# A change to a kernel

A Trainium2 kernel in raw Bass. Each change is traced through the code before it is run; then its result is given, and at the end why.

## The inputs

From the reference program:

~~~python
D_MODEL = 1024
BATCH = 1
SEQ = 256
DEPTH = 1
D_MIX = D_MODEL
D_MLSTM = D_MIX // 2
D_DIFF = D_MIX - D_MLSTM
ML_HEADS = 4
ML_HD = D_MLSTM // ML_HEADS
CONV_W = 4
CHUNK = 128
DA_HEADS = 4
DA_VD = D_DIFF // DA_HEADS
DA_QD = DA_VD // 2
Q_BLOCK = 128
REL_BUCKETS = 32
REL_MAX_DIST = 128
N_GROUPS = 4
EXP_PER_GROUP = 8
N_EXPERTS = N_GROUPS * EXP_PER_GROUP
TOP_K_FINE = 2
D_FF_EXP = 512
EPS = 1e-6
SUBLN_EPS = 1e-5
IN_COLS = 3 * D_MLSTM + 3 * D_DIFF
DEPTH_2 = 2
PLE_DIM = 256
D_FF = 2816
ROPE_THETA = 10000.0
RET_THETA = 10000.0
N_NORMS = 7
A_HEADS = 4
A_DK = 128
A_DV = 128
A_CHUNK = 64
B_Q_HEADS = 8
B_KV_HEADS = 2
B_HEAD_DIM = 64
B_WINDOW = 128
B_BLOCK = 128
C_HEADS = 4
C_DK = 256
C_DV = 512
C_CHUNK = 128
N_EVEN = (DEPTH_2 + 1) // 2
N_ODD = DEPTH_2 // 2
A_KW = A_HEADS * A_DK
A_VW = A_HEADS * A_DV
B_QW = B_Q_HEADS * B_HEAD_DIM
B_KW = B_KV_HEADS * B_HEAD_DIM
EVEN_IN = 2 * A_KW + 2 * A_VW + B_QW + 2 * B_KW
EVEN_OUT = A_VW + B_QW
C_KW = C_HEADS * C_DK
def setup_inputs(seed=0):
    out = dict(first_inputs(seed))
    for name, value in second_inputs(seed + 1).items():
        if name != "x":
            out[name + "_2"] = value
    return out
def setup_inputs(seed=0):
    import zlib
    import numpy as np
    out = dict(_drawn_inputs(seed))
    spreads = {}
    factors = {'b_rg': 3.401,
     'b_re': 3.521,
     'hgrn_lb_2': 6.872,
     'conv_b': 5.058,
     'm_norm_g': 3.312,
     'm_skip': 12.664,
     'da_norm_g': 2.976,
     'norm2_g': 2.815}
    for name, (base, spread) in spreads.items():
        noise = np.random.default_rng([zlib.crc32(name.encode()), seed]).standard_normal(out[name].shape)
        drawn = base * np.exp(spread * noise) if base else spread * noise
        out[name] = __import__('jax').numpy.asarray(drawn.astype(out[name].dtype))
    for name, factor in factors.items():
        out[name] = (out[name] * factor).astype(out[name].dtype)
    return out
~~~

## The kernel

This version passes the check below. Parts that the changes do not touch are left out, as marked.

~~~python
from contextlib import ExitStack
import numpy as np
import concourse.bass as bass
from concourse import mybir
ALU = mybir.AluOpType
ACT = mybir.ActivationFunctionType
F32 = mybir.dt.float32
F32R = mybir.dt.float32r
I32 = mybir.dt.int32
AX = mybir.AxisListType.X
P = 128
T = 256
NT = T // P
D = 1024
KC = D // P
# ... lines 16 to 39 left out
    return np.concatenate(parts, axis=1)
# ... lines 41 to 81 left out
def two_block_kernel(nc, a, out):
# ... lines 83 to 86 left out
    with ctx:
# ... lines 88 to 90 left out
        def sig(name):
            if name not in signals:
                signals[name] = ctx.enter_context(nc.semaphore(name))
            return signals[name]
# ... lines 95 to 104 left out
        scr = sb("scr", [P, 2048])
# ... lines 106 to 110 left out
        sm = sb("sm", [P, 176])
        nrounds_i = sb("nrounds_i", [1, 8], I32)
        acc = ctx.enter_context(nc.psum_tensor("acc", [P, 4, 512], F32))
# ... lines 114 to 116 left out
        def cst(name):
            c0, n = COLS[name]
            if name in ALWAYS_NAMES:
                return cA[:, c0:c0 + n]
            return cB[:, c0:c0 + n]
        ident = cst("ident")
        rd = ah[:, :, :].bitcast(F32)
        pF = arena[:, 0:5120]
        F_C, F_V, F_Z, F_Q, F_K = 0, 1024, 2048, 3072, 4096
# ... lines 126 to 179 left out
        rope = ((arena[:, 7168:7424], arena[:, 7680:7936], arena[:, 7168:7424], arena[:, 7424:7680]),
# ... lines 181 to 183 left out
        junk = arena[:, 4096:6144].rearrange("p (t d) -> p t d", t=NT)
        diag = arena[:, 6144:6400].rearrange("p (t n) -> p t n", t=NT)
        sg = arena[:, 0:2048].rearrange("p (t d) -> p t d", t=NT)
# ... lines 187 to 200 left out
        UB, n = {}, 0
# ... lines 202 to 217 left out
            def more(self, name, n=1):
                self.seen[name] = self.seen.get(name, 0) + n
                self.eng.wait_ge(sig(name), self.seen[name])
            def passed(self, name, n=1):
                self.seen[name] = self.seen.get(name, 0) + n
        def turned_at(c, t0=0, t1=T):
            bank = (pw[:, 0, :], pw[:, 1, :], pw[:, 2, :], pw[:, 2, :], pw[:, 3, :], pw[:, 3, :], acc[:, 1, :], acc[:, 1, :])[c]
# ... lines 225 to 230 left out
        def plain_turned(t, c):
            bank = (acc[:, c // 4, :], pw[:, c // 4, :])[t]
# ... lines 233 to 236 left out
        def _(sp):
            w = Waits(sp)
            def load(ep, u, src, it=0, shape="p k n -> p (k n)"):
# ... lines 240 to 244 left out
                dst = raw[:, slot, :].rearrange("p (k n) -> p k n", k=k)
# ... lines 246 to 253 left out
            def expert_unit(n, x, dst_slot=None, landed="m_landed"):
# ... lines 255 to 263 left out
                dst = space.rearrange("p (k n) -> p k n", k=src.shape[1])
# ... lines 265 to 341 left out
            for t in range(NT):
                for half in range(2):
                    sp.wait_ge(sig("out_ready"), 2 * t + half + 1)
                    part = slice(half * 512, (half + 1) * 512)
# ... lines 346 to 348 left out
        def _(pool):
# ... lines 350 to 416 left out
        def _(pe):
# ... lines 418 to 554 left out
            def diff_out(h):
# ... lines 556 to 562 left out
                v0, v1 = vd[:, 0, h * P:(h + 1) * P], vd[:, 1, h * P:(h + 1) * P]
# ... lines 564 to 790 left out
            pe.sem_inc(sig("b_used"), RING)
            def turn_normed(idle=(0, 14)):
                for t in range(NT):
                    keep_clock(idle[t], acc[:, 0, :] if t else pw[:, 3, :])
                    w.more("diag_ready")
                    for c in range(KC):
                        last = mm(turned_at(c, t * P, (t + 1) * P), x[:, t, c * P:(c + 1) * P], diag[:, t, :])
                        if t == NT - 1 and (c < 2 or c % 2):
                            last.then_inc(sig("turned"), 1)
            def turn_tile(t, spare):
                w.more("diag_ready")
                for c in range(KC):
                    last = mm(tile_turned(t, c, spare), x[:, t, c * P:(c + 1) * P], diag[:, t, :])
                    if c in (0, 1, 4, 7):
                        last.then_inc(sig("turned"), 1)
            def pair_tile(ep, u, t, bank, slots):
# ... lines 807 to 812 stand in the diff
                return last
            def ffn(l, n, idx):
                u0 = UB[(l, f"ffn{n}")]
                if idx == 0:
                    turn_normed((29, 0))
                    pairs_of("b", u0, 0, arriving=True).then_inc(sig("b_used"), 1)
# ... lines 819 to 827 stand in the diff
                    by_tile = idx > 0 and b == 0
                    if not by_tile:
                        pe.wait_ge(sig("ff_gate"), it * 2 + n)
                    pairs_of("b", u, 0, it=it, per=6).then_inc(sig("b_used"), 1)
                    if by_tile:
                        w.more("dve_for_pe", 2)
                        for c in range(2):
                            for t in range(NT):
                                turned = pe.transpose(acc[:, 0, c * T + t * P:c * T + (t + 1) * P], hid_rows[:, t, c * P:(c + 1) * P], ident)
                        turned.then_inc(sig("psum_for_act"), 1)
                    else:
                        pe.wait_ge(sig("ff_up"), it * 2 + n)
                    pairs_of("b", u + 1, 2, it=it, per=6).then_inc(sig("b_used"), 1)
# ... lines 841 to 853 left out
                if n == 2:
                    w.more("p_loaded", 16)
                    pe.wait_ge(sig("ff_gate"), activations(idx, FB - 1))
                    for c in range(2):
                        for t in range(NT):
                            last = pe.transpose(pw[:, 0, c * T + t * P:c * T + (t + 1) * P], pt[:, t, c * P:(c + 1) * P], ident)
                    last.then_inc(sig("psum_for_act"), 1)
# ... lines 861 to 871 stand in the diff
                    return last
                def turn_plain(t):
                    for c in range(KC):
                        last = pe.transpose(plain_turned(t, c), x[:, t, c * P:(c + 1) * P], ident)
                        if c % 4 == 3:
                            last.then_inc(sig("turned"), 1)
                w.more("act_ready")
                weighted(v0, 12, 0, pw[:, 0:2, :], True, True).then_inc(sig("psum_for_act"), 1)
                w.more("dve_for_pe")
                turn_plain(0)
                weighted(v0, 12, 1, pw[:, 2:4, :], True, True).then_inc(sig("b_used"), 1)
                w.more("dve_for_pe")
                w.more("pp_ready")
                turn_plain(1)
                w.more("act_ready", KC)
# ... lines 887 to 895 stand in the diff
                seen = [0]
                def evacuated(n):
                    if n > seen[0]:
                        w.more("proj_evac", n - seen[0])
                        seen[0] = n
                def rotated():
                    evacuated(3)
                    for c in range(4):
                        mm(acc[:, c // 2, (c % 2) * T:(c % 2 + 1) * T], cst("rot"), qb[:, c * T:(c + 1) * T])
                    for g in range(2):
                        mm(acc[:, 2, g * T:(g + 1) * T], cst(f"dup{g}"), kb)
# ... lines 907 to 934 left out
                for p in range(11):
# ... lines 936 to 945 left out
                    last.then_inc(sig("b_used"), 1)
# ... lines 947 to 974 left out
                for h in range(NH):
# ... lines 976 to 981 left out
                    v0, v1 = ia[:, 0, h * P:(h + 1) * P], ia[:, 1, h * P:(h + 1) * P]
# ... lines 983 to 986 left out
                w.more("act_ready", 2)
                o0 = UB[(0, "mix_out")]
# ... lines 989 to 992 left out
                w.more("act_ready", 4)
                last_rows("b", ((o0 + 2, 0), (o0 + 3, 2)), lambda i: None)
            def odd():
                u0 = UB[(1, "mix_in")]
# ... lines 997 to 1003 stand in the diff
                    if h >= 2:
                        w.more("pairs_used")
                    b = acc[:, h % 2, :]
                    for part, (s0, c0, n) in enumerate(((0, 0, T), (P, T, P))):
# ... lines 1008 to 1012 left out
                def attended(h):
# ... lines 1014 to 1018 left out
                    v0, v1 = vo[:, 0, h * 512:(h + 1) * 512], vo[:, 1, h * 512:(h + 1) * 512]
# ... lines 1020 to 1032 left out
                def go_unit(p, bank):
                    features("b", u0 + p, bank).then_inc(sig("b_used"), 1)
                for p in range(2, 10):
# ... lines 1036 to 1039 left out
                    pairs_of("b", u0 + p, 2 - 2 * (p % 2)).then_inc(sig("b_used"), 1)
# ... lines 1041 to 1043 left out
                for v in range(1, 4):
                    if v >= 2:
                        w.more("proj_evac")
                    token_pair("b", u0 + 9 + 2 * v, 2 - 2 * (v % 2)).then_inc(sig("b_used"), 2)
# ... lines 1048 to 1090 left out
        def _(act):
            w = Waits(act)
            def split(ep, u, it=0, per=0):
                act.wait_ge(sig(f"{ep}_landed{u % RING}"), 16 * ((per // RING) * it + (u // RING + 1)))
                act.activation(wh[:, u % RING, :], raw[:, u % RING, :], ACT.Copy).then_inc(sig(f"{ep}_hi"), 1)
            def used(ep, u, it=0, per=0):
                act.wait_ge(sig(f"{ep}_used"), per * it + (u + 1 + RING))
# ... lines 1098 to 1102 left out
            def silu_table():
                act.activation(sm[:, 170:171], cst("tie")[:, 0:1], ACT.Silu)
# ... lines 1105 to 1109 left out
            act.activation(junk1[:, 1, :], x[:, 1, :], ACT.Square, accum_out=sm[:, 11:12]).then_inc(sig("act_step"), 1)
# ... lines 1111 to 1128 left out
            def num_copy(h):
                w.more("heads_ready")
                bank = (acc[:, 2, :], acc[:, 3, :], pw[:, 2, :], pw[:, 3, :])[h]
# ... lines 1132 to 1136 left out
            def diff_exps(h):
                w.more("exponents_ready", 2)
                lo = dlog[h % 2]
                for c in range(2):
                    k = 96 + 4 * (h % 2) + c
                    act.activation(lo[:, c, 0:P], lo[:, c, 0:P], ACT.Exp, bias=sm[:, k:k + 1],
                                   accum_out=sm[:, k + 8:k + 9]).then_inc(sig("exponentials"), 1)
                    act.activation(lo[:, c, P:P + T], lo[:, c, P:P + T], ACT.Exp, bias=sm[:, k + 2:k + 3],
                                   accum_out=sm[:, k + 10:k + 11]).then_inc(sig("exponentials"), 1)
# ... lines 1146 to 1200 left out
            for g in range(2 * NH):
                act.activation(square_out[:, g, :], ob[:, g // NH, g % NH, :], ACT.Square, bias=sm[:, 40 + g:41 + g],
                               accum_out=sm[:, 64 + g:65 + g]).then_inc(sig("squares"), 1)
# ... lines 1204 to 1234 left out
            def square_x(t, to=junk):
                for half in range(2):
                    w.more("x_new")
                    part = slice(half * 512, (half + 1) * 512)
                    act.activation(to[:, t, part], x[:, t, part], ACT.Square,
                                   accum_out=sm[:, 152 + 2 * t + half:153 + 2 * t + half]).then_inc(sig("squares"), 1)
# ... lines 1241 to 1284 left out
            def ahead(u, n):
                for j in range(n):
                    split("b", u + j)
            def high_tile(t, chunks, col, spare):
                for c in chunks:
                    if c in (0, 1, 2, 5):
                        w.more("turned")
                    act.activation(ah[:, c, tok(t)], tile_turned(t, c, spare), ACT.Copy, scale=col(c)).then_inc(sig("high"), 1)
# ... lines 1293 to 1297 left out
            def ffn(l, n, idx):
                u0 = UB[(l, f"ffn{n}")]
                if idx == 0:
                    highs(lambda c: norm_col(0, 0, c))
                def activate(par, it, b):
                    act.wait_ge(sig("ff_gate"), it * 2 + activations(idx, b))
                    g = scr[:, par * 512:(par + 1) * 512]
                    act.activation(g, g, ACT.Silu).then_inc(sig("ff_silu"), 1)
# ... lines 1306 to 1312 stand in the diff
                    split("b", u + 1, it, 6)
                    activate(b % 2, it, b)
                    split("b", u + 2, it, 6)
# ... lines 1316 to 1322 stand in the diff
                            w.more("psum_for_act")
                        else:
                            used("b", u0 + 1)
                        act.activation(gate_tok[:, t, :], pw[:, 2 + t, 0:256], ACT.Silu).then_inc(sig("act_for_dve"), 1)
                    split("b", u0 + 4)
                    w.more("psum_for_act")
# ... lines 1329 to 1343 left out
            def residual_rms(u, factor, normed=True, col=None, spare=0):
                sqrt_table()
                for t in range(NT):
                    between = col is not None and t == 1
                    if t == 0:
                        w.more("first_tile")
                    else:
                        used("b", u)
                    for half in range(2):
                        if half == 1:
                            w.more("gained")
                        act.activation(junk[:, t, half * 512:(half + 1) * 512], acc[:, 2 * t + half, :], ACT.Square,
                                       accum_out=sm[:, 152 + 2 * t + half:153 + 2 * t + half]).then_inc(sig("squares"), 1)
                        if between:
                            high_tile(0, (half,), col, spare)
                    sum_root(t, factor)
# ... lines 1360 to 1404 stand in the diff
                act.activation(sin, trig_in[l], ACT.Sin).then_inc(sig("act_result"), 1)
                act.activation(cos, trig_in[l], ACT.Sin, scale=0.5).then_inc(sig("act_result"), 1)
            def ple(l):
                w.passed("x_new", 4)
                v0 = UB[(l, "ple_proj")]
                w.more("psum_for_act")
                act.activation(pp[:, 0, :].rearrange("p (b n) -> p b n", b=2), pw[:, 0:2, :], ACT.Copy).then_inc(sig("pp_ready"), 1)
                plain_high_tile(0)
                used("b", v0)
# ... lines 1414 to 1420 left out
            def even():
# ... lines 1422 to 1442 left out
                def exponentials(s):
                    for h in (2 * s, 2 * s + 1):
                        k = 96 + 8 * (h % 2)
                        w.more("exponents_ready")
                        for t, (c0, n) in enumerate(((0, P), (P, T))):
                            e = swl[h % 2][:, c0:c0 + n]
                            act.activation(e, e, ACT.Exp, bias=sm[:, k + t:k + t + 1], accum_out=sm[:, k + 2 + t:k + 3 + t]).then_inc(sig("exponentials"), 1)
# ... lines 1450 to 1493 left out
                w.more("dve_result")
                act.activation(sm[:, 72:80], sm[:, 64:72], ACT.Sqrt).then_inc(sig("act_result"), 1)
# ... lines 1496 to 1506 stand in the diff
                    act.activation(arena[:, c0:c0 + 512], pw[:, bank, :], ACT.Silu).then_inc(sig("proj_evac"), 1)
                def evac_v(v):
                    used("b", u0 + (10 + 2 * v if v else 1))
                    bank = (2 - 2 * (v % 2)) if v else 0
                    act.activation(vo[:, :, v * 512:(v + 1) * 512], pw[:, bank:bank + 2, :], ACT.Copy).then_inc(sig("v_copied"), 1)
                    w.more("v_copied")
                    act.sem_inc(sig("proj_evac"), 1)
                def head_copies(h):
                    w.more("heads_ready")
                    for t in range(NT):
# ... lines 1517 to 1519 left out
                        act.activation(acc[:, 2 + t, :], acc[:, 2 + t, :], ACT.Square, accum_out=sm[:, 136 + g:137 + g]).then_inc(sig("ro_copied"), 1)
# ... lines 1521 to 1524 left out
                        c = (2 * b + 8) % 16
                        act.activation(ah[:, c:c + 2, :], two(go[:, b * 512:(b + 1) * 512]), ACT.Copy).then_inc(sig("out_high"), 1)
# ... lines 1527 to 1534 stand in the diff
                        evac_v((j - 14) // 2)
                    if j in (18, 20):
# ... lines 1537 to 1551 left out
                split("b", o0 + 2)
                out_high(2)
                split("b", o0 + 3)
# ... lines 1555 to 1561 stand in the diff
                (even, odd)[l]()
                ffn(l, 2, 2 * l + 1)
                ple(l)
        @block.vector
        def _(dve):
# ... lines 1567 to 1570 left out
            def split(ep, u, it=0, per=0):
                dve.wait_ge(sig(f"{ep}_hi"), per * it + (u + 1))
                dve.tensor_tensor(wl[:, u % RING, :], raw[:, u % RING, :], wh[:, u % RING, :].bitcast(F32),
                                  ALU.subtract).then_inc(sig(f"{ep}_lo"), 1)
            def lows(col):
                for c in range(KC):
# ... lines 1577 to 1580 left out
                    dve.scalar_tensor_tensor(al[:, c, :], turned_at(c), col(c), rd[:, c, :], ALU.mult,
                                             ALU.subtract).then_inc(sig("act_ready"), 1)
            def low_tile(t, chunks, col, spare):
                for c in chunks:
                    if c in (0, 1, 2, 5):
                        w.more("high", 1 if c < 2 else 3)
                    dve.scalar_tensor_tensor(al[:, c, tok(t)], tile_turned(t, c, spare), col(c), rd[:, c, tok(t)], ALU.mult,
                                             ALU.subtract).then_inc(sig("act_ready"), 1)
            def plain_low_tile(t):
                for c in range(KC):
                    if c % 4 == 0:
                        w.more("high", 4)
                    dve.tensor_tensor(al[:, c, tok(t)], plain_turned(t, c), rd[:, c, tok(t)],
                                      ALU.subtract).then_inc(sig("act_ready"), 1)
# ... lines 1595 to 1613 left out
            def convolution():
                w.more("proj_evac", 2)
                w.more("vcol")
                for s in range(4):
                    for c in range(4):
                        src, dst = pF[:, F_C + c * T:F_C + (c + 1) * T], cact[:, c * T:(c + 1) * T]
# ... lines 1620 to 1626 left out
                dve.sem_inc(sig("dve_result"), 1)
            def lam():
# ... lines 1629 to 1631 left out
                dve.sem_inc(sig("lam"), 1)
            def gate_rows():
# ... lines 1634 to 1650 left out
                dve.sem_inc(sig("gate_rows"), 1)
# ... lines 1652 to 1670 left out
            for h in range(NH):
# ... lines 1672 to 1675 left out
                dve.sem_inc(sig("exponents_ready"), 1)
            def diff_max(h):
# ... lines 1678 to 1685 left out
                dve.sem_inc(sig("pairs_used"), 1)
                for t, (c0, n) in enumerate(((0, P), (P, T))):
                    dve.tensor_reduce(sm[:, k + 2 * t:k + 2 * t + 2], lo[:, :, c0:c0 + n], AX, ALU.max, negate=True).then_inc(sig("exponents_ready"), 1)
            def diff_weights(h):
# ... lines 1690 to 1703 left out
                dve.sem_inc(sig("weights_ready"), 1)
# ... lines 1705 to 1710 left out
            for h in range(NH):
                w.more("pairs_ready")
                bank = (acc[:, 2, :], acc[:, 3, :], pw[:, 2, :], pw[:, 3, :])[h]
                then(dve.scalar_tensor_tensor(mw[h], bank[:, 0:384], P ** -0.5, mw[h], ALU.mult, ALU.mult))
                dve.sem_inc(sig("weights_ready"), 1)
# ... lines 1716 to 1799 left out
            def halves(t):
                return [(h, x[:, t, h * 512:(h + 1) * 512]) for h in range(2)]
            def sum_halves(t):
                w.more("squares", 2)
                dve.tensor_tensor(sm[:, 10 + t:11 + t], sm[:, 152 + 2 * t:153 + 2 * t], sm[:, 153 + 2 * t:154 + 2 * t],
                                  ALU.add).then_inc(sig("sum_ready"), 1)
            def rstd(t):
                w.more("rms_ready")
                then(dve.reciprocal(sm[:, 14 + t:15 + t], sm[:, 12 + t:13 + t]))
            w.more("gain_loaded", 16)
            for t in range(NT):
# ... lines 1811 to 1814 left out
                for h, xh in halves(t):
                    dve.tensor_tensor(xh, xh, acc[:, 2 * t + h, :], ALU.add).then_inc(sig("x_new"), 1)
# ... lines 1817 to 1825 left out
            dve.sem_inc(sig("gain_free"), 1)
# ... lines 1827 to 1847 left out
            dve.sem_inc(sig("dve_result"), 1)
# ... lines 1849 to 1861 left out
            dve.sem_inc(sig("dve_result"), 1)
# ... lines 1863 to 1871 left out
            dve.sem_inc(sig("masks"), 1)
# ... lines 1873 to 1883 left out
            dve.sem_inc(sig("positions_read"), 1)
# ... lines 1885 to 1900 left out
            dve.sem_inc(sig("rounds_ready"), 1)
# ... lines 1902 to 1927 left out
            def diagonal(t):
                sum_halves(t)
                rstd(t)
                dve.tensor_scalar(diag[:, t, :], ident, sm[:, 14 + t:15 + t], None, ALU.mult).then_inc(sig("diag_ready"), 1)
            for t in range(NT):
                dve.wait_ge(sig("scattered"), t + 1)
                for h, xh in halves(t):
                    dve.tensor_tensor(xh, xh, acc[:, 2 * t + h, :], ALU.add).then_inc(sig("x_new"), 1)
            w.more("x_new", 4)
            w.more("gain_loaded", 16)
            for t in range(NT):
                sum_halves(t)
                rstd(t)
                for h, xh in halves(t):
                    dve.scalar_tensor_tensor(xh, xh, sm[:, 14 + t:15 + t], gb[:, h * 512:(h + 1) * 512], ALU.mult, ALU.mult).then_inc(sig("x_new"), 1)
            w.more("x_new", 4)
            dve.sem_inc(sig("gain_free"), 1)
# ... lines 1945 to 1948 left out
            def ahead(u, n):
                for j in range(n):
                    split("b", u + j)
            def normed_half(t, h):
                dve.scalar_tensor_tensor(x[:, t, h * 512:(h + 1) * 512], scr[:, t * D + h * 512:t * D + (h + 1) * 512],
                                         sm[:, 14 + t:15 + t], x[:, t, h * 512:(h + 1) * 512],
                                         ALU.mult, ALU.add).then_inc(sig("x_new"), 1)
            def add_normed(u, normed=True, col=None, spare=0):
                w.more("gain_loaded", 16)
                for t in range(NT):
                    between = col is not None and t == 1
                    if t == 0:
                        w.more("first_tile")
                    else:
                        dve.wait_ge(sig("b_used"), u + 1 + RING)
# ... lines 1964 to 1966 left out
                    if between:
                        low_tile(0, (0,), col, spare)
                    w.more("gained")
                    w.more("dve_step")
                    if t == 1:
                        dve.sem_inc(sig("gain_free"), 1)
                    w.more("squares")
                    dve.tensor_tensor(sm[:, 10 + t:11 + t], sm[:, 152 + 2 * t:153 + 2 * t], sm[:, 153 + 2 * t:154 + 2 * t],
                                      ALU.add).then_inc(sig("sum_ready"), 1)
# ... lines 1976 to 1990 stand in the diff
                        dve.sem_inc(sig("dve_for_pe"), 1)
                if col is not None:
                    low_tile(1, range(KC), col, spare)
            def add_gated(normed, col=None):
# ... lines 1995 to 2016 stand in the diff
                        normed_half(t, h)
# ... lines 2018 to 2032 stand in the diff
                u0 = UB[(l, f"ffn{n}")]
                if idx == 0:
                    lows(lambda c: norm_col(0, 0, c))
                    split("b", u0 + 1)
                def activate(par, it, b):
                    hb = scr[:, 1024 + par * 512:1536 + par * 512]
                    g = scr[:, par * 512:(par + 1) * 512]
                    n = activations(idx, b)
                    dve.wait_ge(sig("b_used"), it * 6 + (u0 + (3 * b if b else 1) + RING))
                    dve.reduce_sum(two(g), pw[:, 0:2, :].rearrange("p m (h t) -> p m t h", h=2), AX).then_inc(sig("ff_gate"), 1)
                    dve.wait_ge(sig("b_used"), it * 6 + (u0 + (3 * b + 1 if b else 2) + RING))
# ... lines 2044 to 2076 left out
                if n == 2:
                    w.more("high")
                    dve.tensor_tensor(al[:, 12:14, :], two(pw[:, 0, :]),
                                      rd[:, 12:14, :], ALU.subtract).then_inc(sig("act_ready"), 1)
                add_normed(u0 + 32, n == 1, (lambda c: norm_col(1, 2, c)) if idx == 2 else None, 2)
            def ple(l):
                v0 = UB[(l, "ple_proj")]
                plain_low_tile(0)
                split("b", v0 + 2)
                split("b", v0 + 3)
                plain_low_tile(1)
                split("b", v0 + 4)
                if l == 0:
# ... lines 2090 to 2097 stand in the diff
                then(dve.tensor_scalar(ang, ang, freq, None, ALU.mult))
                magic = 12582912.0
                then(dve.tensor_scalar(k, ang, 1.0 / TWO_PI, magic, ALU.mult, ALU.add))
                then(dve.tensor_scalar(k, k, magic, None, ALU.subtract))
                c1 = 6.28125
                c2 = float(np.round((TWO_PI - c1) * 2 ** 20) / 2 ** 20)
                for c in (c1, c2, TWO_PI - c1 - c2):
# ... lines 2105 to 2110 stand in the diff
            def even():
                u0 = UB[(0, "mix_in")]
# ... lines 2113 to 2119 stand in the diff
                b16 = bsum.rearrange("p (g c) -> p g c", c=64)
                kd16 = kd.rearrange("p (g c) -> p g c", c=64)
                def log_sums():
                    w.more("act_result")
                    dve.tensor_scalar(fk, fk, -1.0, 1.0, ALU.mult, ALU.add).then_inc(sig("dve_step"), 1)
                    for g in range(16):
                        dve.tensor_tensor_scan(bsum[:, g * 64:(g + 1) * 64], cst("mask3")[:, P:P + 64], kd[:, g * 64:(g + 1) * 64],
                                               0.0, ALU.mult, ALU.add).then_inc(sig("dve_step"), 1)
                    w.more("dve_step", 17)
                    dve.sem_inc(sig("dve_result"), 1)
                def remaining_logs():
                    dve.tensor_tensor(kd16, b16[:, :, 63:64].broadcast_to([P, 16, 64]), b16, ALU.subtract).then_inc(sig("dve_result"), 1)
                def decayed():
# ... lines 2133 to 2146 left out
                    dve.sem_inc(sig("hgrn_ready"), 1)
                _, _, cos, sin = rope[0]
# ... lines 2149 to 2152 left out
                def roped():
# ... lines 2154 to 2156 left out
                    dve.tensor_tensor(v4(tmp, 4), q_psum, over(sin, 4), ALU.mult).then_inc(sig("dve_step"), 1)
                    dve.tensor_tensor(v4(qr, 4), v4(qb, 4), over(cos, 4), ALU.mult).then_inc(sig("dve_step"), 1)
                    dve.tensor_tensor(v4(kr, 2), v4(acc[:, 2, :], 2), over(cos, 2), ALU.mult).then_inc(sig("dve_step"), 1)
                    dve.tensor_tensor(v4(scr[:, 1024:1536], 2), v4(acc[:, 3, :], 2), over(sin, 2), ALU.mult).then_inc(sig("dve_step"), 1)
# ... lines 2161 to 2164 left out
                    dve.sem_inc(sig("roped"), 1)
                def forget():
# ... lines 2167 to 2171 left out
                    dve.sem_inc(sig("dve_result"), 1)
                def soft(s):
                    for h in (2 * s, 2 * s + 1):
# ... lines 2175 to 2180 left out
                        dve.sem_inc(sig("pairs_used"), 1)
# ... lines 2182 to 2185 left out
                def weighed(s):
                    for h in (2 * s, 2 * s + 1):
# ... lines 2188 to 2195 left out
                        dve.sem_inc(sig("weights_ready"), 1)
# ... lines 2197 to 2218 left out
                def masked(h):
# ... lines 2220 to 2223 left out
                    dve.sem_inc(sig("pairs_used"), 1)
                    dve.sem_inc(sig("weights_ready"), 1)
# ... lines 2226 to 2229 left out
                for b in range(2):
                    dve.tensor_tensor(al[:, 8 + 2 * b:10 + 2 * b, :], two(acc[:, 2 + b, :]),
                                      rd[:, 8 + 2 * b:10 + 2 * b, :], ALU.subtract).then_inc(sig("act_ready"), 1)
# ... lines 2233 to 2244 left out
                for h in range(NH):
                    w.more("high")
                    dve.tensor_tensor(al[:, h, :], ga[:, h * T:(h + 1) * T], rd[:, h, :], ALU.subtract).then_inc(sig("act_ready"), 1)
                ahead(UB[(0, "ffn2")], 2)
                add_normed(UB[(0, "mix_out")] + 3, col=lambda c: norm_col(0, 4, c))
# ... lines 2250 to 2257 stand in the diff
                    t1, t2 = scr[:, 512:768], scr[:, 768:1024]
                    dve.tensor_tensor(t1, x2, sin, ALU.mult).then_inc(sig("dve_step"), 1)
                    dve.tensor_tensor(t2, x1, sin, ALU.mult).then_inc(sig("dve_step"), 1)
                    w.more("dve_step", 2)
                    dve.tensor_tensor(x1, x1, cos, ALU.mult).then_inc(sig("dve_step"), 1)
                    dve.tensor_tensor(x2, x2, cos, ALU.mult).then_inc(sig("dve_step"), 1)
# ... lines 2264 to 2267 left out
                def decayed(h):
# ... lines 2269 to 2276 left out
                    dve.sem_inc(sig("pairs_used"), 1)
                    dve.sem_inc(sig("weights_ready"), 1)
# ... lines 2279 to 2288 left out
                def evac_qk(p):
                    dve.wait_ge(sig("b_used"), u0 + p + 1 + RING)
                    c, b = (p - 2) * 512, 2 - 2 * (p % 2)
                    then(dve.reduce_sum(two(arena[:, c:c + 512]), pw[:, b:b + 2, :].rearrange("p m (h t) -> p m t h", h=2), AX))
                    dve.sem_inc(sig("qk_evac"), 1)
                o0 = UB[(1, "mix_out")]
                for j in range(3, 24):
# ... lines 2296 to 2301 stand in the diff
                            dve.sem_inc(sig("roped"), 1)
                    if j in (16, 18, 20, 22):
                        decayed((j - 16) // 2)
# ... lines 2305 to 2341 left out
~~~

## The check

Each version is built for the chip and then run in the instruction-level simulator with its race detector on. The run must end, and the outputs must be finite and agree with the reference within bounds. A version can fail by a data race, a semaphore race, a deadlock, NaN or inf, wrong values, a read of memory that it has not written, or a refusal by the build. The simulator fills memory that was never written with NaN and refuses most reads of bytes that still belong to an earlier tile.

## Change 1, to the kernel above

~~~diff
--- before.py
+++ after.py
@@ -807,6 +807,8 @@
                 unit_ready(ep, u + 1)
                 out = pw[:, bank + t, :].rearrange("p (a n) -> p a n", a=2)
                 for k in range(KC):
+                    if t == 0 and k == KC - 1:
+                        turn_tile(1, 2 - bank)
                     w.more("act_ready")
                     last = mm3(out, ah[:, k, tok(t)], al[:, k, tok(t)], wh[:, slots, k * 256:(k + 1) * 256],
                                wl[:, slots, k * 256:(k + 1) * 256], k == 0, k == KC - 1)
@@ -819,9 +821,9 @@
                     pairs_of("b", u0 + 1, 2).then_inc(sig("b_used"), 1)
                 else:
                     slots = slice(u0 % RING, u0 % RING + 2)
-                    turn_tile(0, 0)
+                    if idx != 2:
+                        turn_tile(0, 0)
                     pair_tile("b", u0, 0, 2, slots).then_inc(sig("psum_for_act"), 1)
-                    turn_tile(1, 0)
                     pair_tile("b", u0, 1, 2, slots).then_inc(sig("b_used"), 2)
                 def step(it, b, last=False):
                     u, n = u0 + 2 + 3 * b, activations(idx, b)
@@ -861,11 +863,11 @@
                 last_rows("b", ((u0 + 31, 10), (u0 + 32, 8)), lambda i: pe.wait_ge(sig("ff_ready"), activations(idx, FB - 2 + i)))
             def ple(l):
                 v0 = UB[(l, "ple_proj")]
-                def weighted(u, chunk, t, dst, start, stop):
+                def weighted(u, chunk, t, dst, start, stop, halves=(0, 1)):
                     unit_ready("b", u)
                     s = u % RING
                     for kk in range(2):
-                        for half in range(2):
+                        for half in halves:
                             c = kk * D + half * 512
                             last = mm3(dst[:, half, :], ah[:, chunk + kk, tok(t)], al[:, chunk + kk, tok(t)], wh[:, s, c:c + 512],
                                        wl[:, s, c:c + 512], start and kk == 0, stop and kk == 1)
@@ -887,9 +889,15 @@
                 for j in range(4):
                     last = weighted(v0 + 1 + j, 2 * j, 0, acc[:, 0:2, :], j == 0, j == 3)
                 last.then_inc(sig("first_tile"), 1)
-                for j in range(4):
-                    w.more("act_ready", 2)
-                    weighted(v0 + 1 + j, 2 * j, 1, acc[:, 2:4, :], j == 0, j == 3).then_inc(sig("b_used"), 1)
+                w.more("act_ready", KC)
+                for half in range(2):
+                    for j in range(4):
+                        last = weighted(v0 + 1 + j, 2 * j, 1, acc[:, 2:4, :], j == 0, j == 3, (half,))
+                    if half == 0:
+                        last.then_inc(sig("psum_for_act"), 1)
+                        if l == 0:
+                            turn_tile(0, 0)
+                last.then_inc(sig("b_used"), 4)
             def even():
                 u0 = UB[(0, "mix_in")]
                 turn_normed()
@@ -997,7 +1005,6 @@
                 slots = slice(0, RING, RING - 1)
                 turn_tile(0, 2)
                 pair_tile("b", u0, 0, 0, slots)
-                turn_tile(1, 2)
                 pair_tile("b", u0, 1, 0, slots).then_inc(sig("b_used"), 2)
                 def pairs(h):
                     w.more("roped")
@@ -1306,7 +1313,8 @@
                     act.wait_ge(sig("ff_hid"), it * 2 + activations(idx, b))
                     act.activation(ah[:, 8 + 2 * par:10 + 2 * par, :],
                                    two(scr[:, 1024 + par * 512:1536 + par * 512]), ACT.Copy).then_inc(sig("ff_high"), 1)
-                silu_table()
+                if idx == 0:
+                    silu_table()
                 def step(it, b):
                     u = u0 + 2 + 3 * b
                     split("b", u, it, 6)
@@ -1316,7 +1324,8 @@
                 if idx == 0:
                     step(0, 0)
                 else:
-                    split("b", u0 + 2)
+                    if idx == 2:
+                        split("b", u0 + 2)
                     split("b", u0 + 3)
                     for t in range(NT):
                         if t == 0:
@@ -1360,45 +1369,49 @@
                     if between:
                         high_tile(0, (2, 3, 4), col, spare)
                     if normed:
-                        squares_of_x(t)
-                        if between:
-                            high_tile(0, (5, 6, 7), col, spare)
+                        for half in range(2):
+                            square_of_x(t, half)
+                            if between and half == 0:
+                                high_tile(0, (5, 6, 7), col, spare)
                         sum_root(t)
                 if col is not None:
+                    if spare == 0:
+                        silu_table()
                     high_tile(1, range(KC), col, spare)
-            def squares_of_x(t):
-                for half in range(2):
-                    w.more("x_new")
-                    part = slice(half * 512, (half + 1) * 512)
-                    act.activation(junk[:, t, part], x[:, t, part], ACT.Square,
-                                   accum_out=sm[:, 152 + 2 * t + half:153 + 2 * t + half]).then_inc(sig("squares"), 1)
+            def square_of_x(t, half):
+                w.more("x_new")
+                part = slice(half * 512, (half + 1) * 512)
+                act.activation(junk[:, t, part], x[:, t, part], ACT.Square,
+                               accum_out=sm[:, 152 + 2 * t + half:153 + 2 * t + half]).then_inc(sig("squares"), 1)
             def gated_rms(u, col=None):
                 for t in range(NT):
-                    between = col is not None and t == 1
                     act.activation(sm[:, 158:159], cst("tie")[:, 0:1], ACT.Sigmoid)
                     if t == 0:
                         w.more("first_tile")
-                    else:
-                        used("b", u)
                     for half in range(2):
+                        if t == 1 and half == 0:
+                            w.more("psum_for_act")
+                        if t == 1 and half == 1:
+                            if col is not None:
+                                high_tile(0, range(KC), col, 0)
+                            used("b", u)
                         act.activation(sg[:, t, half * 512:(half + 1) * 512], acc[:, 2 * t + half, :], ACT.Sigmoid).then_inc(sig("act_for_dve"), 1)
-                    if between:
-                        high_tile(0, (0, 1), col, 0)
+                        if half == 0:
+                            square_of_y(t, half)
                     sqrt_table()
-                    for half in range(2):
-                        w.more("ple_y")
-                        act.activation(junk[:, t, half * 512:(half + 1) * 512], sg[:, t, half * 512:(half + 1) * 512], ACT.Square,
-                                       accum_out=sm[:, 152 + 2 * t + half:153 + 2 * t + half]).then_inc(sig("squares"), 1)
+                    square_of_y(t, 1)
                     sum_root(t)
-                    if between:
-                        high_tile(0, (2, 3, 4), col, 0)
                     if col is not None:
-                        squares_of_x(t)
-                        if between:
-                            high_tile(0, (5, 6, 7), col, 0)
+                        for half in range(2):
+                            square_of_x(t, half)
                         sum_root(t)
                 if col is not None:
+                    silu_table()
                     high_tile(1, range(KC), col, 0)
+            def square_of_y(t, half):
+                w.more("ple_y")
+                act.activation(junk[:, t, half * 512:(half + 1) * 512], sg[:, t, half * 512:(half + 1) * 512], ACT.Square,
+                               accum_out=sm[:, 152 + 2 * t + half:153 + 2 * t + half]).then_inc(sig("squares"), 1)
             def trig(l):
                 w.more("dve_result")
                 _, _, cos, sin = rope[l]
@@ -1496,11 +1509,10 @@
                 for h in range(NH):
                     w.more("head_gated")
                     act.activation(ah[:, h, :], ga[:, h * T:(h + 1) * T], ACT.Copy).then_inc(sig("high"), 1)
-                ahead(UB[(0, "ffn2")], 2)
+                ahead(UB[(0, "ffn2")], 3)
                 residual_rms(UB[(0, "mix_out")] + 3, 1.0, col=lambda c: norm_col(0, 4, c))
             def odd():
                 u0 = UB[(1, "mix_in")]
-                trig(1)
                 def evac_go(p, bank):
                     used("b", u0 + p)
                     c0 = 8192 + (ODD_ORDER[p] - 16) * 512
@@ -1527,8 +1539,10 @@
                 o0 = UB[(1, "mix_out")]
                 for j in range(3, 24):
                     split("b", u0 + j)
-                    if j == 5:
+                    if j == 4:
                         evac_v(0)
+                    if j == 7:
+                        trig(1)
                     if j == 13:
                         evac_go(10, 2)
                     if j in (16, 18, 20):
@@ -1555,7 +1569,7 @@
                 out_high(3)
                 for j in range(4, 8):
                     split("b", o0 + j)
-                ahead(UB[(1, "ffn2")], 2)
+                ahead(UB[(1, "ffn2")], 3)
                 residual_rms(o0 + 7, 1.0, col=lambda c: norm_col(1, 4, c))
             for l in range(2):
                 ffn(l, 1, 2 * l)
@@ -1976,15 +1990,17 @@
                     if between:
                         low_tile(0, (1,), col, spare)
                     rstd(t)
-                    for h in range(2):
-                        normed_half(t, h)
+                    normed_half(t, 0)
                     if between:
                         low_tile(0, (2, 3, 4), col, spare)
+                    normed_half(t, 1)
+                    if between:
+                        low_tile(0, (5, 6, 7), col, spare)
                     w.more("x_new", 2)
+                    if spare == 2 and t == 0:
+                        dve.sem_inc(sig("pos_space"), 1)
                     if normed:
                         sum_halves(t)
-                        if between:
-                            low_tile(0, (5, 6, 7), col, spare)
                         rstd(t)
                         dve.tensor_scalar(diag[:, t, :], ident, sm[:, 14 + t:15 + t], None, ALU.mult).then_inc(sig("diag_ready"), 1)
                     else:
@@ -1995,22 +2011,17 @@
                 w.passed("first_tile")
                 w.more("gain_loaded", 16)
                 for t in range(NT):
-                    between = col is not None and t == 1
                     for h in range(2):
+                        if t == 1 and h == 1 and col is not None:
+                            low_tile(0, range(KC), col, 0)
                         part = slice(h * 512, (h + 1) * 512)
                         w.more("act_for_dve")
                         dve.tensor_tensor(sg[:, t, part], sg[:, t, part], pp[:, t, part], ALU.mult).then_inc(sig("ple_y"), 1)
-                    if between:
-                        low_tile(0, (0,), col, 0)
-                    w.more("ple_y", 2)
-                    for h in range(2):
-                        part = slice(h * 512, (h + 1) * 512)
+                        w.more("ple_y")
                         dve.tensor_tensor(scr[:, t * D + h * 512:t * D + (h + 1) * 512], sg[:, t, part], gb[:, part], ALU.mult).then_inc(sig("dve_step"), 1)
                     w.more("dve_step", 2)
                     if t == 1:
                         dve.sem_inc(sig("gain_free"), 1)
-                    if between:
-                        low_tile(0, (1,), col, 0)
                     sum_halves(t)
                     rstd(t)
                     for h in range(2):
@@ -2018,15 +2029,9 @@
                         if not normed:
                             w.more("x_new")
                             dve.sem_inc(sig("out_ready"), 1)
-                    if between:
-                        low_tile(0, (2, 3, 4), col, 0)
                     if normed:
                         w.more("x_new", 2)
-                        sum_halves(t)
-                        if between:
-                            low_tile(0, (5, 6, 7), col, 0)
-                        rstd(t)
-                        dve.tensor_scalar(diag[:, t, :], ident, sm[:, 14 + t:15 + t], None, ALU.mult).then_inc(sig("diag_ready"), 1)
+                        diagonal(t)
                 if col is not None:
                     low_tile(1, range(KC), col, 0)
             def ffn(l, n, idx):
@@ -2090,8 +2095,8 @@
                     ahead(v0 + 5, 2)
                 w.more("pp_late")
                 add_gated(l == 0, (lambda c: norm_col(1, 0, c)) if l == 0 else None)
-            def trig(l, freq):
-                pos, k, cos, sin = rope[l]
+            def trig_angles(l, freq):
+                pos, k, _, _ = rope[l]
                 ang = trig_in[l]
                 w.more("pos", 32)
                 then(dve.tensor_copy(ang, pos.bitcast(I32)))
@@ -2105,6 +2110,8 @@
                     then(dve.scalar_tensor_tensor(ang, k, -c, ang, ALU.mult, ALU.add))
                 then(dve.tensor_scalar(ang, ang, 3.1415925, -3.1415925, ALU.min, ALU.max))
                 dve.sem_inc(sig("dve_result"), 1)
+            def trig_cosines(l):
+                _, _, cos, _ = rope[l]
                 w.more("act_result", 2)
                 then(dve.tensor_tensor(cos, cos, cos, ALU.mult))
                 then(dve.tensor_scalar(cos, cos, -2.0, 1.0, ALU.mult, ALU.add))
@@ -2113,7 +2120,8 @@
                 split("b", u0 + 2)
                 lows(lambda c: norm_col(0, 2, c))
                 dve.sem_inc(sig("pos_space"), 1)
-                trig(0, cst("freq_b"))
+                trig_angles(0, cst("freq_b"))
+                trig_cosines(0)
                 dve.tensor_tensor(sm[:, 120:124], vcol[:, P + V_LB:P + V_LB + 4], vcol[:, P + V_LB + 4:P + V_LB + 8], ALU.subtract).then_inc(sig("dve_result"), 1)
                 w.more("act_result")
                 then(dve.tensor_scalar(sm[:, 128:132], sm[:, 124:128], -1.0, 1.0, ALU.mult, ALU.add))
@@ -2250,8 +2258,6 @@
             def odd():
                 u0 = UB[(1, "mix_in")]
                 split("b", u0 + 2)
-                dve.sem_inc(sig("pos_space"), 1)
-                trig(1, cst("freq_c"))
                 _, _, cos, sin = rope[1]
                 def turn(c):
                     x1, x2 = (arena[:, (2 * c + k) * T:(2 * c + k + 1) * T] for k in range(2))
@@ -2296,6 +2302,10 @@
                     if 5 <= j < 13:
                         evac_qk(j - 3)
                     split("b", u0 + j)
+                    if j == 6:
+                        trig_angles(1, cst("freq_c"))
+                    if j == 8:
+                        trig_cosines(1)
                     if 11 <= j < 19:
                         turn((j - 11) // 2 + 4 * ((j - 11) % 2))
                         if j % 2 == 0:
~~~

### Trace

1. The diff in order.
- PE `pair_tile`: `turn_tile(1, 2 - bank)` now runs at t=0, k=7. It touches `diag_ready`, `turned` and PSUM banks, the spare `pw` banks among them.
- PE `ffn`: `turn_tile(0, 0)` only for idx 1 and 3.
- PE `ple`: `weighted` gains `halves`. Tile 1 goes bank by bank (`acc` 2, then 3), with one `psum_for_act` between, `turn_tile(0, 0)` for l=0, and `b_used` +4 at the end.
- PE `odd`: the separate `turn_tile(1, 2)` is removed.
- ACT: `silu_table` is moved, the split of `u0+2` is moved, and squares go by half. `gated_rms` is reordered, `ahead(...,3)` replaces 2, `evac_v(0)` moves to j=4 and `trig(1)` to j=7.
- DVE: `add_normed` and `add_gated` are reordered. `pos_space` is raised in `add_normed` if `spare == 2 and t == 0`. `trig` is split in two, and odd's own `pos_space` increment is removed.

2. `pair_tile`: can PE wait for tile 1's diagonal while DVE waits for PE? The diagonal of tile 1 comes after the `low_tile(0, ...)` calls of add_normed, or after `low_tile(0, range(KC), ...)` in add_gated. None of those needs the product of k=7. PE has tile 0 already turned, so DVE reaches `diag_ready`, and PE then turns tile 1 and waits for the eighth `act_ready`. There is no cycle. With bank=2 the spare is 0, and with bank=0 it is 2, matching the old arguments. The body of `tile_turned` is left out, so its exact banks are not decided here. DVE's last tile-0 low is earlier on the same queue than the `diag` write, with semaphore-gated work between.

3. `ple` counts. Old tile 1: four trips of `w.more("act_ready", 2)`, eight in all; new: `KC` = 8 once. Old `b_used`: 4 increments; new: one of 4. Do units v0+1..v0+4 stay resident for both halves? They already served tile 0 with no release, and none is released before the end. The prefetch of v0+5 and v0+6 does not need those four slots if the ring holds six, as `per=6` suggests. ACT asks for v0+7 only in ffn idx 2, after gated_rms.

4. gated_rms, t=1. ACT waits for `psum_for_act` (PE, after bank 2), runs Sigmoid half 0, then `square_of_y` waits for one `ple_y`. DVE: `act_for_dve`, multiply, `ple_y`, a wait on it, then the gain product. ACT then does eight highs from `turn_tile(0, 0)`, whose `diag_ready` came from DVE at t=0. DVE at h=1 does eight lows, waiting 1+1+3+3 highs. ACT next waits `used`, and PE finishes half 1 without either. The order closes. With l=1, `col` is None on both engines, PE skips the turn, and `psum_for_act` is still raised and consumed once.

5. Accumulation: half 0 closes k=1 of j=3 in bank 2 before half 1 starts bank 3. Splitting by bank does not mix groups.

6. add_normed against residual_rms, t=1. DVE: half 0, lows 2-4, half 1, lows 5-7. ACT: highs 2-4, square of x half 0 (one `x_new`), highs 5-7, square half 1. Lows 5-7 wait for highs 5-7, which need only half 0's `x_new`. No cycle, and `squares` still totals two per sum.

7. Splits: idx 1 and 3 get u0, u0+1, u0+2 from `ahead(...,3)`, then `split("b", u0 + 3)`. Idx 2 gets two ahead, then u0+2 and u0+3. Each is split once and in order. Silu preloading: idx 0 by its own call, 1 and 3 by spare 0 with col, 2 by gated_rms.

8. Rope of layer 1. DVE runs `trig_angles(1)` after split j=6. ACT runs `trig(1)` after split j=7, waiting `dve_result`. DVE's split j=8 needs ACT's high of j=8, which follows `trig(1)`; that needs only angles issued at j=6. `trig_cosines` then takes two `act_result`. The first `turn` is at j=11, after the cosines of j=8. No deadlock.

9. Now `pos_space`. Who reaches `if spare == 2 and t == 0`? The ffn call is `add_normed(u0 + 32, n == 1, (lambda c: norm_col(1, 2, c)) if idx == 2 else None, 2)`. The conditional chooses only `col`; the final `2` is passed for every idx. So the increment happens in all four ffns, not only before odd.

10. The count by hand. Before the change: even gives 1, odd gives 2. After: idx 0 gives 1, even's retained `dve.sem_inc(sig("pos_space"), 1)` gives 2, idx 1 gives 3, idx 2 gives 4, idx 3 gives 5. The waiter is in left-out lines that the diff does not alter. As the old kernel ran with two increments in all, its thresholds cannot exceed 2. The layer 1 position load, which had to wait for odd, is now permitted from the start of even, before idx 1, `ple` and idx 2 have used their buffers.

11. Does layer 0 suffer? Its position goes to `arena[:, 7168:7424]`, and the permission comes at tile 0 of idx 0. Printed users there are `junk` 4096:6144 and `diag` 6144:6400, which are disjoint. Nothing printed makes that early load harmful.

12. Does layer 1 suffer? The destination `rope[1]` is left out. The new increment follows `w.more("x_new", 2)`, exactly where tile 0's `normed_half` has finished reading `scr[:, 0:1024]`, and odd's scratch begins at `scr[:, 512:768]`. This placement suggests, without proving, a destination in the space released there. If so, ffn idx 2 uses it for gate data, `g = scr[:, par * 512:(par + 1) * 512]`, and for `normed_half` reads.

13. Could the queue close the gap by itself? Weight loads follow `b_used`, which would delay the issue into ffn idx 2 or later. But `b_used` is raised by PE and runs a ring ahead. It does not cover DVE's later reads of `scr` in add_normed. The DMA completes by its own semaphore, and only `pos_space` expressed that the destination was free. `w.more("pos", 32)` orders the DMA before the angle computation, not after the earlier readers.

14. Weighing: steps 2 to 8 close. The open fault is the unconditional spare of 2, which makes the layer 1 guard vacuous by the time its loader reaches it. The likely first report is an unordered DMA write against DVE or ACT accesses in ffn idx 2; wrong values would come behind it. The left-out destination and load position leave room for a pass. The forecast is a data race.

Verdict before the run: it fails with a data race (chance of passing: 35 in 100).

### Result

The version failed with a data race.

~~~text
RaceCondition: Single-core race (core 0)
WRITE(scr) without proper synchronization with prior op WRITE(scr) that updates pos to 48, but this WRITE only waited on pos >= 32. The prior op is SDMA packets on SWDGE queue 0 (qPoolDynamic) engines 0,1,2,3,4,5,6,7,8,9,10,11,12,13,14,15 (#35 on engine 0).
Prior Instruction I-830 :  PL DMACopy wait:S[pos_space]>=2 out=[dt.int32@scr_set+512:[[2048, 128], [1, 256]]] in=[dt.int32@in_positions_2_set:[[0, 128], [1, 256]]] queue=qPoolDynamic mode=Copy oob_is_err=True cce_op=AluOpType.bypass single_packet=False ant_dge_precooked=False  update:S[pos]+=16
Current Instruction I-10187 : DVE TensorReduce wait:S[b_used]>=95 out=[dt.float32@scr_set+512:[[2048, 128], [1, 512]]] in=[dt.float32@pw_set:[[2048, 128], [512, 2], [1, 256], [256, 2]]] op=AluOpType.add axis=AxisListType.X  update:S[ff_gate]++1
~~~

## Trying a fix

Steps 9, 10 and 12 found it. I-830 writes `scr` columns 512 to 767 once `pos_space` reaches 2, a count met too early; I-10187 is the gate `reduce_sum` into `scr`. A repair must confine the new increment to idx 2, which `col` identifies when `spare` is 2.

~~~diff
--- before.py
+++ after.py
@@ -1998,5 +1998,5 @@
                         low_tile(0, (5, 6, 7), col, spare)
                     w.more("x_new", 2)
-                    if spare == 2 and t == 0:
+                    if spare == 2 and col is not None and t == 0:
                         dve.sem_inc(sig("pos_space"), 1)
                     if normed:
~~~

With `spare == 2`, `col` is set only for idx 2, so even supplies count 1 and idx 2 supplies count 2 after both halves of tile 0 have read `scr`. Tile 1 reads from column 1024 on, clear of the load. The remaining risk lies in the left-out parts of `rope[1]` and in a fault from the reordered PSUM turns that the first race hid. A pass is the likelier outcome. Chance of passing: 75 in 100.

The patched version passed the check.

The pass agrees with the count: among printed lines, even and idx 2 now raise `pos_space` once each. The try's "must" is too strict: by step 10's count, a layer 1 load that waited for 4 would also come after idx 2's increment. The patched version was not run on a chip. The patch cures the fault and gives up no part of the change that the message concerns. The other hunks ran only together with it, so none is proven alone. The forecast's doubt about `rope[1]` rested on left-out lines; the run met no second fault.

## Why change 1 failed

Against the compute engines, a DMA's destination needs order in both directions: later readers and writers wait until its data has landed, and the DMA waits until earlier users are done. Here `pos` gives the first and `pos_space` the second; the rule comes from the message and the code. Before the change, odd's own increment supplied the second count, after idx 2.

A chip would be harmed: gate writes can overwrite positions before `trig_angles(1)`, or the DMA gate data (not run).

The trace in hindsight. The forecast of a data race was right, and by the real cause. Step 9 decided it by seeing that the final `2` is passed for every idx; step 10's recount holds.

Steps 12 and 13 rested on left-out lines, the destination of `rope[1]` and the load's place on its queue. The message settles the first as `scr` and step 10's bound as a threshold of exactly 2. Where on the Pool queue the load stands is still not printed. Step 13 was wrong to let weight loads delay it: the printed `load` stands in the SP block, and the message puts I-830 on Pool's queue, so those loads do not hold it back in queue order. The patched version bears out the closings of steps 2 to 8 in the simulator only.

To carry over. When a semaphore increment moves into a helper shared by several callers, list every call with the values that its condition tests and recount the total against the waiter's threshold, since a surplus increment can open a later guard early. One that is ordered after the wait, or after the increments that the wait counts, does not.
